# A change to a kernel

A Trainium2 kernel in raw Bass. Each change is traced through the code before it is run; then its result is given, and at the end why.

## The inputs

From the reference program:

~~~python
D_MODEL = 1024
BATCH = 1
SEQ = 512
DEPTH = 2
MEM_LEN = 256
EPS = 1e-6
NEG_INF = -1e30
FORCE_SCORE = 1e4
POOL_WIDTH = D_MODEL // 2
POOL_WINDOWS = (2, 4, 8, 16)
POOL_GROUPS = len(POOL_WINDOWS)
POOL_GROUP_DIM = POOL_WIDTH // POOL_GROUPS
DN_WIDTH = D_MODEL - POOL_WIDTH
DN_HEAD_DIM = 128
DN_HEADS = DN_WIDTH // DN_HEAD_DIM
DN_CONV = 4
DN_CHUNK = 64
A_SIZES = (POOL_WIDTH, DN_WIDTH, DN_WIDTH, DN_WIDTH, DN_WIDTH, DN_HEADS, DN_HEADS)
IN_A_COLS = POOL_WIDTH + 4 * DN_WIDTH + 2 * DN_HEADS
NSA_HEAD_DIM = 64
NSA_HEADS = D_MODEL // NSA_HEAD_DIM
NSA_GROUPS = 4
NSA_REP = NSA_HEADS // NSA_GROUPS
NSA_KV = NSA_GROUPS * NSA_HEAD_DIM
CMP_LEN = 32
CMP_STRIDE = 16
CMP_HIDDEN = 2 * NSA_HEAD_DIM
SLC_LEN = 64
SLC_TOP = 16
WINDOW = 512
NSA_QBLOCK = 32
C_SIZES = (D_MODEL, NSA_KV, NSA_KV, NSA_KV, NSA_KV, NSA_KV, NSA_KV, 3 * NSA_HEADS)
IN_C_COLS = D_MODEL + 6 * NSA_KV + 3 * NSA_HEADS
XA_HEADS = 4
XA_HEAD_DIM = D_MODEL // XA_HEADS
FF_DIM = 4 * D_MODEL
def setup_inputs(seed=0):
    out = dict(first_inputs(seed))
    for name, value in second_inputs(seed + 1).items():
        if name != "x":
            out[name + "_2"] = value
    return out
def setup_inputs(seed=0):
    import zlib
    import numpy as np
    out = dict(_drawn_inputs(seed))
    spreads = {}
    factors = {'c_pe_k': 8.0,
     'xa_ln': 8.0,
     'xa_mem_ln': 4.777,
     'a_q_gain_2': 8.0,
     'a_k_gain_2': 8.0,
     'a_sinks_2': 8.0,
     'b_conv_b_2': 8.0,
     'c_gamma_2': 8.0}
    for name, (base, spread) in spreads.items():
        noise = np.random.default_rng([zlib.crc32(name.encode()), seed]).standard_normal(out[name].shape)
        drawn = base * np.exp(spread * noise) if base else spread * noise
        out[name] = jnp.asarray(drawn.astype(out[name].dtype))
    for name, factor in factors.items():
        out[name] = (out[name] * factor).astype(out[name].dtype)
    return out
~~~

## The kernel

This version passes the check below. Parts that the changes do not touch are left out, as marked.

~~~python
from contextlib import ExitStack
import concourse.bass as bass
from concourse import mybir
F32 = mybir.dt.float32
U32 = mybir.dt.uint32
ALU = mybir.AluOpType
ACT = mybir.ActivationFunctionType
AX = mybir.AxisListType
P = 128
D = 1024
KB = D // P
T1 = 512
META = 16
T2 = T1 + META
MEM = 256
NTW = 256
# ... lines 17 to 69 left out
NORM = {}
def _norm(name, per, groups):
    global _b, _g
    before = list(NORM.values())[-1]["group0"] if NORM else 0
# ... lines 74 to 112 left out
def build(nc, x_dram, mem_in, meta_in, w_tiles, w_narrow, w_cmp, consts, pick_halves, params, out, stop=None):
    ctx = ExitStack()
    with ctx:
        def sb(name, shape, dt=F32):
            return ctx.enter_context(nc.sbuf_tensor(name, shape, dt))
        def sem(name):
            return ctx.enter_context(nc.semaphore(name))
        resid = sb("resid", [P, KB, T2])
        xn = sb("xn", [P, KB * T2])
        ring = [sb(f"ring{j}", [P, KB, NTW]) for j in range(2)]
        Z = sb("Z", [P, 32 * T2])
        AUX = sb("AUX", [P, 20 * T2])
        SCR = sb("SCR", [P, 12 * T2])
# ... lines 126 to 128 left out
        tiny = sb("tiny", [P, 288])
        PL = ctx.enter_context(nc.psum_tensor("PL", [P, 4, 512], F32))
        PX = ctx.enter_context(nc.psum_tensor("PX", [P, 4, 512], F32))
# ... lines 132 to 137 left out
        def blocks(buf, T, at=0, n=None):
            n = (buf.shape[1] // T - at) if n is None else n
            return buf[:, at * T:(at + n) * T].rearrange("p (b t) -> p b t", t=T)
        Z1, Z2 = blocks(Z, T1, 0, 32), blocks(Z, T2, 0, 32)
        X1, X2 = blocks(xn, T1, 0, 8), blocks(xn, T2, 0, 8)
        A1, A2 = blocks(AUX, T1, 0, 20), blocks(AUX, T2, 0, 20)
        S2 = blocks(SCR, T2, 0, 12)
        res1 = resid[:, :, META:T2]
        ident = K("ident")
        sq_buf, std_buf = S2[:, 4:8], S2[:, 8:10]
        acc_buf = S2[:, 0, :]
# ... lines 149 to 155 stand in the diff
        cmp_in = sem("cmp_in")
# ... lines 157 to 179 left out
        tab_done = sem("tab_done")
# ... lines 181 to 195 left out
        wq_sq, wq_sum, wq_root, wq_row, wq_vps, wq_v, wq_tab = (
# ... lines 197 to 205 stand in the diff
        ml_d, ml_exp, ml_kq, ml_p, ml_acc, ml_sb, ml_den, ml_out = (
# ... lines 207 to 225 left out
        N_S, N_BANK = 4, 3
        Sbuf = [SCR[:, 512 * j:512 * (j + 1)] for j in range(N_S)]
# ... lines 228 to 230 left out
        pt_bank = [PX[:, 3, :], PL[:, 1, :], PL[:, 3, :]]
# ... lines 232 to 244 left out
        padded_cmp = AUX[:, 8192:9344]
        gates = AUX[:, 9344:9536].rearrange("p (i g) -> p i g", i=4)
        gate_rows = AUX[:, 9536:10048]
        cPT = [AUX[0:64, 512 * j:512 * (j + 1)] for j in range(2)]
        cmp_m, cmp_s = tiny[:, 216:224], tiny[:, 224:232]
        NCMP = 31
        NSA = [("cmp", 0)]
        for _pr in range(8):
            for _a, _b in ((3, 0), (2, 1)):
                for _br in range(2):
                    NSA += [("job", _pr, _i, _e, _br) for _i in (_a, _b) for _e in range(2)]
# ... lines 256 to 268 stand in the diff
            g, blk, swp = pr // 2, (12, 16)[br], (14, 18)[br]
            return (blk if g % 2 == e else swp) + g // 2
        QUADS = ["xq0", "xo0", "f10", "f20", "c_out", "xq1", "xo1", "f11", "f21",
# ... lines 272 to 276 left out
        HEADS["c_out"] = [(0, 3), (3, 4)]
# ... lines 278 to 308 left out
        def quad_work(name):
            kind, h = quad_kind(name), LIN[name]["T"] // 2
            buf, at = {"Ain": (AUX, 8704), "Aout": (AUX, 6016), "B_in": (AUX, 6016), "B_out": (AUX, 8 * T2 + 5120),
# ... lines 312 to 317 left out
        def x_sum(name, chunk):
# ... lines 319 to 328 left out
            else:
                buf, at = {"xq": (Z, 12288), "xo": (Z, 12288), "f1": (AUX, 0), "c_out": (xn, 0), "Aout": (Z, 0), "C_out": (AUX, 4480),
# ... lines 331 to 370 left out
        def swap_of(b):
            return 0 if b >= 8 else 1 + b // 4
# ... lines 373 to 413 left out
        nm = [tiny[:, 249 + 8 * j:250 + 8 * j] for j in range(N_S)]
        sm = [tiny[:, 250 + 8 * j:251 + 8 * j] for j in range(N_S)]
        es = [tiny[:, 251 + 8 * j:252 + 8 * j] for j in range(N_S)]
        rc = [tiny[:, 252 + 8 * j:253 + 8 * j] for j in range(N_S)]
# ... lines 418 to 460 left out
        SH = [[SCR[:, 1552 + 256 * e + 128 * j:1680 + 256 * e + 128 * j] for j in range(2)] for e in range(2)]
# ... lines 462 to 474 left out
        HG_STATES = [t for t in HG_OUTPUTS if t[1] < NT2 - 1]
# ... lines 476 to 591 left out
        def _(sp):
            def load(n, j):
# ... lines 594 to 600 stand in the diff
                    sp.wait_ge(lin_done, 4 * i + 2 * j - 2)
                    load(2 * i + j, j)
            s, v = layer_done(len(LAYERS) - 1)
            for b in range(0, KB, 2):
                sp.wait_ge(s, v - 6 + b if s is psum_free else v)
                sp.dma_start(out[:, b:b + 2, :], res1[:, b:b + 2, :]).then_inc(out_sem, 16)
            sp.wait_ge(out_sem, 16 * KB // 2)
        @block.tensor
        def _(pe):
# ... lines 610 to 616 left out
            def norm(name, ready=()):
                src, dst, gain, inv, T = norm_spec(name)
                N = NORM[name]
                G = N["groups"]
# ... lines 621 to 635 left out
                if G == 1:
                    rows, lhs = P, lambda b: K("ones")
                if G > 1:
                    rows, lhs, pick = G, lambda b: K("sum_row", 7 - b // N["per"], 7 - b // N["per"] + G), K("pick")
# ... lines 640 to 727 left out
            def row_spread(name, g):
                N = NORM[name]
                G = N["groups"]
# ... lines 731 to 738 left out
            def attention(name):
# ... lines 740 to 749 left out
                def turn(n):
                    job, J = jobs[n], J0 + n
                    pe.wait_ge(sc_nrm, J + 1)
                    if J >= N_BANK:
                        pe.wait_ge(pt_sb, J - N_BANK + 1)
                    nq = job["nq"]
                    for c, (k0, kn, _) in enumerate(job["chunks"]):
                        mm = pe.transpose(pt_bank[J % N_BANK][0:kn, P * c:P * c + nq], Sbuf[J % N_S][0:nq, k0:k0 + kn],
                                          ident[0:nq, 0:nq])
                    mm.then_inc(pt_ps, 1)
                def values(n):
                    job, J = jobs[n], J0 + n
                    G = G0 + job["group"]
# ... lines 763 to 795 left out
                def turned(i):
                    blk, c = (8, 4)[i // 4], i % 4
                    if i >= 2:
                        pe.wait_ge(kv_sb, i - 1)
                    for h in range(H4):
                        mm = pe.transpose(PX[:, 1 + 2 * (i % 2), P * h:P * h + P], A1[:, blk + h, P * c:P * c + P], ident)
                    mm.then_inc(kv_ps, 1)
# ... lines 803 to 1003 left out
            def nsa():
# ... lines 1005 to 1048 left out
                for u in range(C_FIRST):
# ... lines 1050 to 1066 left out
                        gate_projection()
                    if u >= 12:
# ... lines 1069 to 1083 stand in the diff
                    ps = sc_bank[n % 3]
                    if unit[-1] >= 3:
                        pe.wait_ge(na_max, unit[-1] - 2)
                    if NSA[n][0] == "cmp":
                        pr = NSA[n][1]
                        arrived(pr)
                        for i in range(4):
                            mm = pe.matmul(ps[:, 64 * i:64 * i + 64], Z1[:, pr, P * i:P * i + P],
                                           ck[:, pr // 2].rearrange("p e n -> p (e n)"), start=True, stop=True)
                        mm.then_inc(na_s, 1)
                        return
                    for n in unit:
                        _, pr, i, e, br = NSA[n]
# ... lines 1097 to 1111 stand in the diff
                        return
# ... lines 1113 to 1143 stand in the diff
                quadrants(n + "_in", prepared=n)
                L = LIN[n + "_z"]
                def gate_part(u, k0, k1):
# ... lines 1147 to 1150 left out
                    for k in range(k0, k1):
                        for c, a, e in halves(T2):
                            mm = pe.matmul(PL[:, 2 * h + c, 0:e - a], ring[t % 2][:, k, P * h:P * h + P], X2[:, k, a:e],
# ... lines 1154 to 1208 left out
                def turn(m):
                    nq, k0, k1 = w_span(m // 4)
                    pe.wait_ge(wa_nrm, N_W * i + m + 1)
                    if m:
                        pe.wait_ge(wa_pt, N_W * i + m)
                    for c, a in enumerate(range(k0, k1, P)):
                        kn = min(P, k1 - a)
                        for h in range(4):
                            mm = pe.transpose(PL[0:kn, c, nq * h:nq * h + nq], wS[m % 3][0:nq, h, P * c:P * c + kn],
                                              ident[0:nq, 0:nq])
                    mm.then_inc(wa_tps, 1)
                def values(m):
                    q_tile, g = m // 4, m % 4
                    nq, k0, k1 = w_span(q_tile)
                    pe.wait_ge(wa_pt, N_W * i + m + 1)
                    if m >= 2:
                        pe.wait_ge(wa_oc, N_W * i + m - 1)
                    for c, a in enumerate(range(k0, k1, P)):
                        kn = min(P, k1 - a)
                        pairs = wPT[m % 2][0:kn, c, 0:4 * nq].rearrange("p (x e t) -> p e x t", x=2, e=2)
                        for e in range(2):
                            mm = pe.matmul(PL[half(e), 2 + m % 2, 0:2 * nq].rearrange("p (x t) -> p x t", x=2),
                                           vdup[0:kn, a // P, g, 0:64], pairs[:, e], start=c == 0, stop=a + P >= k1)
                    mm.then_inc(wa_o, 1)
# ... lines 1233 to 1471 left out
        def _(act):
            own = [0]
            def step(ins):
                own[0] += 1
                ins.then_inc(act_step, 1)
                act.wait_ge(act_step, own[0])
# ... lines 1478 to 1489 left out
            def prepared_square(name, b):
                host, src, T = PREPARED_IN[name], norm_spec(name)[0], norm_spec(name)[-1]
# ... lines 1492 to 1498 stand in the diff
                        act.wait_ge(norm_sq_used, N["block0"])
# ... lines 1500 to 1506 stand in the diff
                    act.wait_ge(norm_sq_used, N["block0"] + b - 4)
                sq = sq_buf[:, (N["block0"] + b) % 4, 0:T] if b else acc_buf[:, 0:T]
                act.activation(sq, src[b], ACT.Square).then_inc(norm_sq, 1)
            def joined_squares(b):
# ... lines 1511 to 1516 left out
                for x in range(2):
# ... lines 1518 to 1521 left out
                    act.activation(sq, res1[:, b, :], ACT.Square,
                                   scale=Q("final_ln", b, b + 1) if x else 1.0).then_inc(norm_sq, 1)
            def final_root():
                N = NORM["final"]
                act.wait_ge(norm_sq_used, N["block0"] + 8)
                act.activation(factors("final"), PX[:, 1, :], ACT.Sqrt, scale=1.0 / D, bias=K("eps", 0, 1)).then_inc(norm_std, 1)
            def norm_root(name):
# ... lines 1529 to 1532 left out
                rows = P if N["groups"] == 1 else N["groups"]
# ... lines 1534 to 1548 left out
            def first_product(name, g):
# ... lines 1550 to 1553 left out
                act.activation(quad_work(name)[2 + n % 2], quad_bank(name, "m1"), ACT.Copy).then_inc(qd_c, 1)
# ... lines 1555 to 1574 left out
            def root(name):
                N, T = NORM[name], norm_spec(name)[-1]
                G = N["groups"]
# ... lines 1578 to 1583 left out
                def exps(n):
                    job, J = jobs[n], J0 + n
                    nq, b = job["nq"], J % N_S
                    act.wait_ge(sc_max, J + 1)
                    src, scale = sc_bank[J % N_BANK], job["scale"]
                    if J >= N_S:
                        act.wait_ge(pt_ps, J - N_S + 1)
                    act.activation(Sbuf[b][0:nq, 0:job["nk"]], src[0:nq, 0:job["nk"]], ACT.Exp, scale=scale,
                                   bias=nm[b][0:nq], accum_out=sm[b][0:nq]).then_inc(sc_exp, 1)
# ... lines 1593 to 1655 left out
                def turned(i):
                    c = i % 4
                    act.wait_ge(kv_ps, i + 1)
                    if i % 4 == 0:
                        act.wait_ge(norm_done, NORM["dn_qk"]["group0"] + (4 if i == 0 else 8))
                    for h in range(H4):
                        ins = act.activation((vtm, ktm)[i // 4][:, c, h, :], PX[:, 1 + 2 * (i % 2), P * h:P * h + P], ACT.Copy,
                                             scale=(beC, kdC)[i // 4][:, c, h:h + 1])
                    ins.then_inc(kv_sb, 1)
# ... lines 1665 to 1687 left out
            def memory(l, ready):
# ... lines 1689 to 1691 left out
                for j in range(2):
                    for q in range(2):
                        ps = t_step()
                        act.activation(xvt[:, j, 512 * q:512 * q + 512], ps, ACT.Copy).then_inc(t_sb, 1)
                attention(f"mem{l}")
                quadrants(f"xo{l}")
            def nsa(ready):
                norm("c", ready)
                for b in range(4):
# ... lines 1701 to 1710 left out
                    act.activation(strided[64:128, x, :, g + 1, :], every(Z1[64:128, 8 + b, :], 1), ACT.Copy).then_inc(t_sb, 1)
# ... lines 1712 to 1722 left out
                for n in range(8):
                    ps = t_step()
                    act.activation((vpad_s, vpad_w)[n // 4][:, n % 4, :, 64:128], ps[:, 0:256].rearrange("p (g c) -> p g c", g=4),
                                   ACT.Copy).then_inc(t_sb, 1)
# ... lines 1727 to 1732 left out
                    if n == 5:
                        ps = t_step()
                        for e in range(2):
                            r = slice(32 * e, 32 * e + 32)
                            ins = act.activation(cv[r, :, 64 * e:64 * e + 64], ps[r, 0:256].rearrange("p (g c) -> p g c", g=4),
                                                 ACT.Copy)
                        ins.then_inc(t_sb, 1)
                t_step()
                act.wait_ge(na_rows, 1)
                act.activation(gate_rows[0:48, :], gate_rows[0:48, :], ACT.Sigmoid).then_inc(t_sb, 1)
                for blk in (14, 18):
                    for b in range(2):
                        ps = t_step()
                        act.activation(Z1[:, blk + b, :], ps, ACT.Copy).then_inc(t_sb, 1)
                ps = t_step()
                step(act.activation(gates, ps[:, 0:192].rearrange("p (i g) -> p i g", i=4), ACT.Copy))
# ... lines 1749 to 1778 stand in the diff
                norm(n, ready)
# ... lines 1780 to 1787 left out
                act.activation(pair(qk_rows, T2), psb(PX[0:20], w_pair("sum", 0), T2), ACT.Sqrt, scale=1.0 / 64,
                               bias=K("eps", 0, 1)[0:20]).then_inc(wq_root, 1)
# ... lines 1790 to 1796 stand in the diff
                    d = vdup[:, 2 * x:2 * x + 2, :, :].rearrange("p k g c -> p (k g) c")
                    src = PX[:, at + x, :].rearrange("p (n c) -> p n c", c=64)
                    ins = act.activation(d[:, :, 0:64], src, ACT.Copy)
# ... lines 1800 to 1802 left out
                act.activation(vdup[0:META, 4, :, 0:64], src, ACT.Copy).then_inc(wq_v, 1)
# ... lines 1804 to 1810 left out
                act.activation(w_rs[0:META, 4, :], PX[0:META, at, 80:100], ACT.Copy, scale=-0.125).then_inc(wq_rs, 1)
                open_gate(1)
                open_gate(2)
                for x in range(2):
                    act.wait_ge(wq_kn, 2 * i + x + 1)
                    act.dma_start(keyp[64:128, 2 * x, 1, :], Z2[0:64, 8 + x, :]).then_inc(key_half[x], 16)
                    act.dma_start(keyp[0:64, 2 * x + 1, 0, :], Z2[64:128, 8 + x, :]).then_inc(key_half[x], 16)
                    act.activation(keyp[0:64, 2 * x, 0, :], Z2[0:64, 8 + x, :], ACT.Copy)
                    act.activation(keyp[64:128, 2 * x + 1, 1, :], Z2[64:128, 8 + x, :], ACT.Copy).then_inc(wq_kd, 1)
                for u in range(3, 8):
                    open_gate(u)
                def exps(m):
                    nq, k0, k1 = w_span(m // 4)
                    j = m % 3
                    act.wait_ge(wa_max, N_W * i + m + 1)
                    act.activation(w_es[j][0:nq], w_es[j][0:nq], ACT.Exp)
                    for h in range(4):
                        S = wS[j][0:nq, h, 0:k1 - k0]
                        ins = act.activation(S, S, ACT.Exp, scale=-1.0, bias=w_nm[j][0:nq, h:h + 1],
                                             accum_out=w_sm[j][0:nq, h:h + 1])
                    ins.then_inc(wa_exp, 1)
                def turned(m):
                    nq, k0, k1 = w_span(m // 4)
                    act.wait_ge(wa_tps, N_W * i + m + 1)
                    if m >= 2:
                        act.wait_ge(wa_o, N_W * i + m - 1)
                    for c, a in enumerate(range(k0, k1, P)):
                        kn = min(P, k1 - a)
                        ins = act.activation(wPT[m % 2][0:kn, c, 0:4 * nq], PL[0:kn, c, 0:4 * nq], ACT.Copy)
                    ins.then_inc(wa_pt, 1)
                def outputs(m):
# ... lines 1842 to 1845 left out
                    act.activation(Z2[:, 12 + 2 * g:14 + 2 * g, P * q_tile:P * q_tile + nq], src, ACT.Copy).then_inc(wa_oc, 1)
# ... lines 1847 to 1912 left out
            def hgrn(ready):
# ... lines 1914 to 1922 left out
                for n, (j, q) in enumerate(CV_STEPS):
                    w = min(P, T2 - P * j)
                    act.wait_ge(vt_ps, 20 + n + 1)
                    act.activation(vt_c[0:w, j, 512 * q:512 * q + 512], PX[0:w, 2 + n % 2, :], ACT.Copy).then_inc(vt_sb, 1)
# ... lines 1927 to 1936 left out
                def output(h, c):
                    w = min(P, T2 - P * c)
                    m = HG_OUTPUTS.index((h, c))
                    act.wait_ge(hg_o, m + 1)
                    act.activation(Z2[:, h, P * c:P * c + w], PL[:, 1 + 2 * (m % 2), 0:w], ACT.Copy).then_inc(hg_osb, 1)
                def keys_turned(h):
                    act.wait_ge(hg_kt, h + 1)
                    act.activation(kTt[h % 2], PX[:, 2, :].rearrange("p (c t) -> p c t", c=4), ACT.Copy).then_inc(hg_ktsb, 1)
# ... lines 1945 to 1961 left out
                for m in range(30, 40):
                    output(*HG_OUTPUTS[m])
# ... lines 1964 to 1969 left out
                quadrants("C_out")
# ... lines 1971 to 1977 stand in the diff
            act.sem_inc(psum_free, 2)
            for k, layer in enumerate(LAYERS):
# ... lines 1980 to 1997 left out
        def _(dve):
# ... lines 1999 to 2002 left out
            def step(ins):
                counted(ins)
                dve.wait_ge(dve_step, own[0])
            ntab = [0]
# ... lines 2007 to 2043 left out
            def norm(name):
                src, dst, gain, inv, T = norm_spec(name)
                N = NORM[name]
                rows = P if N["groups"] == 1 else N["groups"]
# ... lines 2048 to 2054 stand in the diff
                if N["groups"] == 1:
                    dve.wait_ge(norm_rows, rooted(name))
# ... lines 2057 to 2115 left out
            def weight_sums(name, t, part):
                L, w, (s1, s2, s4) = LIN[name], ring[t % 2], w_sum(name, t % 2)
                a11, a21, a12, a22 = (w[:, j::2, P * i:P * i + P] for j in range(2) for i in range(2))
                if part == 0:
                    dve.wait_ge(ring_in[t % 2], ((L["tile0"] + t) // 2 + 1) * 16)
                    dve.wait_ge(lin_done, 2 * (L["tile0"] + t) - 2)
                    counted(dve.tensor_tensor(s1, a21, a22, ALU.add))
                    counted(dve.tensor_tensor(a21, a11, a21, ALU.subtract))
                    dve.wait_ge(dve_step, own[0] - 1)
                    counted(dve.tensor_tensor(s2, s1, a11, ALU.subtract))
                else:
                    dve.wait_ge(dve_step, own[0])
                    dve.tensor_tensor(s4, a12, s2, ALU.subtract).then_inc(qd_s, 1)
# ... lines 2129 to 2253 left out
                    freed(dve.tensor_tensor(hi[:, low], hi[:, low] if kind == "add" else u_high, m["m4"], ALU.subtract))
# ... lines 2255 to 2258 left out
            def attention(name):
                jobs, J0, G0 = JOBS[name], job0[name], group0[name]
                def bias_max(n):
                    job, J = jobs[n], J0 + n
# ... lines 2263 to 2266 left out
                    dve.tensor_scalar(nm[b][0:nq], mx[b][0:nq], -job["scale"], None, ALU.mult).then_inc(sc_max, 1)
                def normalise(n):
                    job, J = jobs[n], J0 + n
                    nq, nk, b = job["nq"], job["nk"], J % N_S
                    dve.wait_ge(sc_exp, J + 1)
                    step(dve.reciprocal(rc[b][0:nq], sm[b][0:nq]))
                    S = Sbuf[b][0:nq, 0:nk]
                    dve.tensor_scalar(S, S, rc[b][0:nq], 1.0, ALU.mult, ALU.mult).then_inc(sc_nrm, 1)
                def output(n):
                    job, J = jobs[n], J0 + n
                    if not job["last"]:
                        return
                    G = G0 + job["group"]
                    dve.wait_ge(pv_done, J + 1)
                    for e, o in enumerate(job["outs"]):
                        ins = dve.tensor_copy(o, PL[:, 2 * (G % 2), P * e:P * e + job["nq"]])
                    ins.then_inc(o_done, 1)
# ... lines 2284 to 2299 left out
            def nsa():
                norm("c")
                at = per["delta"] + per["mem0"] + 16
                def projected(u, bank):
                    dve.wait_ge(lin_done, 2 * LIN["c_in"]["tile0"] + u + 1)
                    from_psum("c_in", Z1[:, C_ORDER[u], :], PL[:, bank, :])
                for u in range(C_FIRST):
                    projected(u, 2 * (u % 2))
                    if u == 12:
                        dve.wait_ge(t_ps, at + 1)
                        dve.tensor_tensor(gate_rows[0:48, :], PX[0:48, at % 4, :], factors("c")[0:48], ALU.mult).then_inc(na_rows, 1)
                dve.wait_ge(t_sb, per["delta"] + per["mem0"] + per["nsa"])
# ... lines 2312 to 2329 stand in the diff
                                                           groups(sc_bank[n % 3][:, 0:256])[:, :, e, :], ALU.mult, ALU.add)
                        step(ins)
                        step(dve.tensor_reduce(cmp_m, S.rearrange("p (i n) -> p i n", n=32), AX.X, ALU.max))
                        dve.tensor_tensor(S.rearrange("p (i n) -> p i n", n=32), S.rearrange("p (i n) -> p i n", n=32),
                                          cmp_m.rearrange("p (i n) -> p i n", n=1).broadcast_to([P, 8, 32]),
# ... lines 2335 to 2382 stand in the diff
                sums_tail("c_out", 0, (3, 4))
                quadrants("c_out")
            def delta():
# ... lines 2386 to 2418 left out
                for u in range(LIN["a_in"]["units"]):
# ... lines 2420 to 2434 left out
                    if u == 14:
                        rows = std_buf[0:8, 1, 0:T1]
# ... lines 2437 to 2517 left out
            def window(i):
# ... lines 2519 to 2521 left out
                def scaled_residual(t):
                    f, g = factors("final"), norm_spec("final")[2]
                    if t == 2:
                        dve.wait_ge(norm_std, rooted("final"))
                        dve.reciprocal(f, f).then_inc(norm_rows, 1)
# ... lines 2527 to 2539 left out
                if i == 0:
# ... lines 2541 to 2547 stand in the diff
                    dve.tensor_tensor(Z2[:, b, :], Z2[:, b, :], tmp, ALU.add).then_inc(wq_rope, 1)
                dve.wait_ge(wq_root, i + 1)
                dve.reciprocal(qk_rows, qk_rows).then_inc(wq_row, 1)
# ... lines 2551 to 2585 left out
                def normalise(m):
                    nq, k0, k1 = w_span(m // 4)
                    j = m % 3
                    dve.wait_ge(wa_exp, N_W * i + m + 1)
                    step(dve.tensor_tensor(w_sm[j][0:nq], w_sm[j][0:nq], w_es[j][0:nq], ALU.add))
                    step(dve.reciprocal(w_rc[j][0:nq], w_sm[j][0:nq]))
                    for h in range(4):
                        S = wS[j][0:nq, h, 0:k1 - k0]
                        ins = dve.tensor_scalar(S, S, w_rc[j][0:nq, h:h + 1], None, ALU.mult)
                    ins.then_inc(wa_nrm, 1)
# ... lines 2596 to 2785 left out
            def hgrn():
# ... lines 2787 to 2904 left out
                for u in range(5, 8):
                    copy_out("C_z", u)
                    if u == 5:
                        dve.wait_ge(norm_std, rooted("C_o"))
                        rows = std_buf[0:8, N["index"] % 2, 0:T]
                        dve.reciprocal(rows, rows).then_inc(norm_rows, 1)
# ... lines 2911 to 2961 left out
        def _(pool):
# ... lines 2963 to 2969 stand in the diff
                    q_tile, g = m // 4, m % 4
# ... lines 2971 to 2989 left out
            def norm_spread(name):
                i, T = SPREADS.index(name), norm_spec(name)[-1]
                rows = std_buf[0:8, NORM[name]["index"] % 2, 0:T]
                pool.wait_ge(norm_rows, rooted(name))
                pool.dma_start(norm_scratch[8 * i:8 * i + 8, 0:T], rows).then_inc(spread_out, 16)
# ... lines 2995 to 3009 left out
            if "nsa" in LAYERS:
# ... lines 3011 to 3013 left out
                nc.gpsimd.memset(vpad_s, 0.0)
# ... lines 3015 to 3020 stand in the diff
            for i in range(2):
# ... lines 3022 to 3127 left out
~~~

## The check

Each version is built for the chip and then run in the instruction-level simulator with its race detector on. The run must end, and the outputs must be finite and agree with the reference within bounds. A version can fail by a data race, a semaphore race, a deadlock, NaN or inf, wrong values, a read of memory that it has not written, or a refusal by the build. The simulator fills memory that was never written with NaN and refuses most reads of bytes that still belong to an earlier tile.

## Change 1, to the kernel above

~~~diff
--- before.py
+++ after.py
@@ -149,7 +149,7 @@
         final_acc = std_buf[:, NORM["A0"]["index"] % 2, :]
         both_gains = tiny[:, 280:288]
         meta_sq = tiny[:, 0:8 * META].rearrange("p (b t) -> p b t", b=8)
-        x_in = [sem(f"x_in{j}") for j in range(4)]
+        act_in = [sem(f"act_in{j}") for j in range(4)]
         first_in, par_in, dn_rows = sem("first_in"), sem("par_in"), sem("dn_rows")
         io_in = sem("io_in")
         mem_sem = sem("mem_sem")
@@ -197,9 +197,9 @@
             sem(n) for n in ("wq_sq", "wq_sum", "wq_root", "wq_row", "wq_vps", "wq_v", "wq_tab"))
         wq_cos, wq_rope, wq_tps, wq_rs, wq_kbc, wq_kn, wq_kd, wq_z = (
             sem(n) for n in ("wq_cos", "wq_rope", "wq_tps", "wq_rs", "wq_kbc", "wq_kn", "wq_kd", "wq_z"))
-        swap_in, key_half = [sem(f"swap_in{j}") for j in range(3)], [sem(f"key_half{x}") for x in range(2)]
-        na_rows, na_s, na_max, na_exp, na_nrm, na_tps, na_pt, na_v, na_done = (
-            sem(n) for n in ("na_rows", "na_s", "na_max", "na_exp", "na_nrm", "na_tps", "na_pt", "na_v", "na_done"))
+        key_half = [sem(f"key_half{x}") for x in range(2)]
+        na_rows, na_s, na_max, na_exp, na_inv, na_cmp, na_nrm, na_pd, na_tps, na_pt, na_v, na_done = (
+            sem(n) for n in ("na_rows", "na_s", "na_max", "na_exp", "na_inv", "na_cmp", "na_nrm", "na_pd", "na_tps", "na_pt", "na_v", "na_done"))
         wa_s, wa_max, wa_exp, wa_nrm, wa_tps, wa_pt, wa_o, wa_oc, wa_out = (
             sem(n) for n in ("wa_s", "wa_max", "wa_exp", "wa_nrm", "wa_tps", "wa_pt", "wa_o", "wa_oc", "wa_out"))
         conv_done, conv_act = sem("conv_done"), sem("conv_act")
@@ -256,13 +256,30 @@
                 if _a == 3 and _pr < 7:
                     NSA.append(("cmp", _pr + 1))
         NSA_JOB = [sum(t[0] == "job" for t in NSA[:n]) for n in range(len(NSA))]
+        NSA_ENTRY = [n for n, t in enumerate(NSA) if t[0] == "job"]
         NSA_GROUPS = [(pr, i) for pr in range(8) for i in (3, 0, 2, 1)]
         NSA_UNITS = [(n,) if t[0] == "cmp" else (n, n + 1) for n, t in enumerate(NSA) if t[0] == "cmp" or t[3] == 0]
-        PTpair = [SCR[:, 512 * (N_S + j):512 * (N_S + j + 1)] for j in range(4)]
+        N_JS, N_PT = 8, 4
+        jobS = [buf[:, c:c + 512] for buf, a in ((SCR, 0), (SCR, 1024), (AUX, 1024), (SCR, 9 * T2)) for c in (a, a + 512)]
+        cmpS = [SCR[:, 9 * T2 + 1024 + 256 * j:9 * T2 + 1280 + 256 * j] for j in range(2)]
+        PTpair = [SCR[:, 2048 + 512 * j:2560 + 512 * j] for j in range(N_PT)]
+        job_nm, job_sm, job_rc = (tiny[:, 8 * x:8 * x + 8] for x in range(3))
         CMP_AT = [NSA.index(("cmp", pr)) for pr in range(8)]
         C_FIRST = 14
-        Q_SLOTS = list(range(8)) + [8 + 5 * j for j in range(16)]
-        Q_PART = {at: (C_FIRST + n // 4, n % 4) for n, at in enumerate(Q_SLOTS)}
+        Q_PART = {1 + 9 * n // 8: (C_FIRST + n // 8, n % 8) for n in range(48)}
+        def nsa_rows(n):
+            return cmpS[NSA[n][1] % 2] if NSA[n][0] == "cmp" else jobS[NSA_JOB[n] % N_JS]
+        def turned_by_dve(n):
+            return NSA[n][0] == "job" and NSA[n][3:] == (1, 0)
+        def nsa_bank(n):
+            return PL[:, 1, :] if NSA[n][0] == "job" and NSA[n][3] else PX[:, 3, :]
+        def nsa_copied(n):
+            who = turned_by_dve(n)
+            return na_pd if who else na_pt, sum(turned_by_dve(q) == who for q in range(n + 1))
+        def nsa_before(n):
+            upper = NSA[n][0] == "job" and NSA[n][3] == 1
+            same = [q for q in range(n) if (NSA[q][0] == "job" and NSA[q][3] == 1) == upper]
+            return same[-1] if same else None
         def nsa_group(pr, i):
             return NSA_GROUPS.index((pr, i))
         def nsa_keys(pr, e, br):
@@ -594,7 +611,7 @@
                 sp.dma_start(ring[j][:], w_tiles[bass.ds(n, 1)].rearrange("a p (k n) -> (a p) k n", k=KB)
                              ).then_inc(ring_in[j], 16)
             load(0, 0)
-            sp.wait_ge(x_in[3], 16)
+            sp.wait_ge(act_in[3], 16)
             load(1, 1)
             with sp.Fori(1, last_tile // 2) as i:
                 for j in range(2):
@@ -1069,15 +1086,14 @@
                         for b in range(2):
                             swapped((12, 16)[u - 12] + b)
                 gates_turned()
-                def query_quarter(u, part):
+                def query_part(u, k):
                     L, t = LIN["c_in"], u // 2
-                    if part == 0:
+                    if k == 0:
                         pe.wait_ge(ring_in[t % 2], ((L["tile0"] + t) // 2 + 1) * 16)
                         pe.wait_ge(psum_free, u0 + u + 2)
-                    for k in (2 * part, 2 * part + 1):
-                        mm = pe.matmul(PL[:, 3, :], ring[t % 2][:, k, P * (u % 2):P * (u % 2) + P], X1[:, k, :],
-                                       start=k == 0, stop=k == KB - 1)
-                    if part == 3:
+                    mm = pe.matmul(PL[:, 3, :], ring[t % 2][:, k, P * (u % 2):P * (u % 2) + P], X1[:, k, :],
+                                   start=k == 0, stop=k == KB - 1)
+                    if k == KB - 1:
                         mm.then_inc(lin_done, 1)
                 def scores(unit):
                     n = unit[0]
@@ -1097,15 +1113,17 @@
                         pe.matmul(sc_bank[n % 3][:, 0:P * (i + 1)], Z1[half(e), pr, P * i:P * i + P],
                                   Z1[half(e), nsa_keys(pr, e, br), 0:P * (i + 1)], start=True, stop=True).then_inc(na_s, 1)
                 def turn(n):
-                    pe.wait_ge(na_nrm, n + 1)
-                    if n >= 2:
-                        pe.wait_ge(na_pt, n - 1)
+                    S, bank = nsa_rows(n), nsa_bank(n)
+                    if nsa_before(n) is not None:
+                        pe.wait_ge(*nsa_copied(nsa_before(n)))
                     if NSA[n][0] == "cmp":
+                        pe.wait_ge(na_cmp, NSA[n][1] + 1)
                         for i in range(4):
-                            mm = pe.transpose(pt_bank[n % 2][0:64, P * i:P * i + P], Sbuf[n % N_S][:, 64 * i:64 * i + 64], ident)
+                            mm = pe.transpose(bank[0:64, P * i:P * i + P], S[:, 64 * i:64 * i + 64], ident)
                     else:
+                        pe.wait_ge(na_nrm, NSA_JOB[n] + 1)
                         for j in range(NSA[n][2] + 1):
-                            mm = pe.transpose(pt_bank[n % 2][:, P * j:P * j + P], Sbuf[n % N_S][:, P * j:P * j + P], ident)
+                            mm = pe.transpose(bank[:, P * j:P * j + P], S[:, P * j:P * j + P], ident)
                     mm.then_inc(na_tps, 1)
                 def values(unit):
                     if NSA[unit[0]][0] == "cmp":
@@ -1113,31 +1131,31 @@
                     _, pr, i, e, br = NSA[unit[0]]
                     g, G = pr // 2, nsa_group(pr, i)
                     o = PL[:, 2 * (G % 2), 0:P]
-                    pe.wait_ge(na_pt, unit[1] + 1)
+                    for n in unit:
+                        pe.wait_ge(*nsa_copied(n))
                     if br == 0:
                         if G >= 2:
                             pe.wait_ge(na_done, G - 1)
-                        pe.wait_ge(na_pt, CMP_AT[pr] + 1)
+                        pe.wait_ge(*nsa_copied(CMP_AT[pr]))
                         pe.matmul(o, cv[0:64, g, :], cPT[pr % 2][:, P * i:P * i + P], start=True, stop=False)
                     for j in range(i + 1):
                         for e, n in enumerate(unit):
                             mm = pe.matmul(o[half(e)], (vpad_s, vpad_w)[br][:, j, g, 64:128],
-                                           PTpair[NSA_JOB[n] % 4][:, P * j:P * j + P], start=False, stop=br == 1 and j == i)
+                                           PTpair[NSA_JOB[n] % N_PT][:, P * j:P * j + P], start=False, stop=br == 1 and j == i)
                     mm.then_inc(na_v, 2)
                 pe.wait_ge(t_sb, nt[0])
                 pe.wait_ge(psum_free, u0 + 2 + C_FIRST)
                 scores(NSA_UNITS[0])
-                for k in range(len(NSA_UNITS) + 2):
+                for k in range(len(NSA_UNITS) + 3):
+                    if 2 <= k < len(NSA_UNITS) + 2:
+                        for n in NSA_UNITS[k - 2]:
+                            turn(n)
                     if k + 1 < len(NSA_UNITS):
                         scores(NSA_UNITS[k + 1])
-                    for n in (NSA_UNITS[k] if k < len(NSA_UNITS) else ()):
-                        if n in Q_PART:
-                            query_quarter(*Q_PART[n])
-                    if 1 <= k <= len(NSA_UNITS):
-                        for n in NSA_UNITS[k - 1]:
-                            turn(n)
-                    if k >= 2:
-                        values(NSA_UNITS[k - 2])
+                    if k >= 3:
+                        values(NSA_UNITS[k - 3])
+                    if k in Q_PART:
+                        query_part(*Q_PART[k])
                 quadrants("c_out", [(na_done, 31)], source=(na_done, 0, 4))
             def window(i):
                 n = f"A{i}"
@@ -1492,7 +1510,7 @@
                 N = NORM[name]
                 if b == 0:
                     if name == "a":
-                        act.wait_ge(x_in[0], 16)
+                        act.wait_ge(act_in[0], 16)
                     else:
                         act.wait_ge(lin_done, 2 * LIN[host]["tile0"] + 1)
                     if N["block0"]:
@@ -1500,7 +1518,7 @@
                     if name[:3] == "mem":
                         act.wait_ge(mem_sem, 16 * (int(name[3]) + 1))
                 if name == "a":
-                    act.wait_ge(x_in[b // 2], 16)
+                    act.wait_ge(act_in[b // 2], 16)
                 elif name[:2] not in ("me", "xa"):
                     act.wait_ge(psum_free, evacuated(host) - 7 + b)
                 if b >= 5:
@@ -1749,30 +1767,33 @@
                 act.activation(gates[:, 0, 0:46:3], gates[:, 0, 0:46:3], ACT.Identity, scale=K("cmp_any", 0, 1)
                                ).then_inc(t_sb, 1)
                 def exps(n):
-                    S = Sbuf[n % N_S]
+                    S = nsa_rows(n)
                     act.wait_ge(na_max, n + 1)
                     if NSA[n][0] == "cmp":
-                        act.activation(S[:, 0:256], S[:, 0:256], ACT.Exp, scale=0.125).then_inc(na_exp, 1)
+                        act.activation(S, S, ACT.Exp, scale=0.125).then_inc(na_exp, 1)
                         return
-                    S = S[:, 0:P * (NSA[n][2] + 1)]
-                    act.activation(S, S, ACT.Exp, scale=-1.0, bias=nm[n % N_S], accum_out=sm[n % N_S]).then_inc(na_exp, 1)
+                    S, j = S[:, 0:P * (NSA[n][2] + 1)], NSA_JOB[n] % N_JS
+                    act.activation(S, S, ACT.Exp, scale=-1.0, bias=job_nm[:, j:j + 1], accum_out=job_sm[:, j:j + 1]).then_inc(na_exp, 1)
                 def turned(n):
                     act.wait_ge(na_tps, n + 1)
                     if NSA[n][0] == "cmp":
                         pr = NSA[n][1]
                         if pr >= 2:
                             act.wait_ge(na_v, 16 * (pr - 1))
-                        act.activation(cPT[pr % 2], pt_bank[n % 2][0:64, :], ACT.Copy).then_inc(na_pt, 1)
+                        act.activation(cPT[pr % 2], nsa_bank(n)[0:64, :], ACT.Copy).then_inc(na_pt, 1)
                         return
                     m, w = NSA_JOB[n], P * (NSA[n][2] + 1)
-                    if m >= 4:
-                        act.wait_ge(na_v, m - 3)
-                    act.activation(PTpair[m % 4][:, 0:w], pt_bank[n % 2][:, 0:w], ACT.Copy).then_inc(na_pt, 1)
-                for n in range(len(NSA) + 2):
-                    if n < len(NSA):
-                        exps(n)
-                    if n >= 2:
-                        turned(n - 2)
+                    if m >= N_PT:
+                        act.wait_ge(na_v, m - N_PT + 1)
+                    act.activation(PTpair[m % N_PT][:, 0:w], nsa_bank(n)[:, 0:w], ACT.Copy).then_inc(na_pt, 1)
+                for k in range(len(NSA_UNITS) + 2):
+                    late = [n for n in (NSA_UNITS[k - 2] if k >= 2 else ()) if not turned_by_dve(n)]
+                    early = NSA_UNITS[k] if k < len(NSA_UNITS) else ()
+                    for x in range(2):
+                        for n in early[x:x + 1]:
+                            exps(n)
+                        for n in late[x:x + 1]:
+                            turned(n)
                 quadrants("c_out")
             def window(i, ready):
                 n = f"A{i}"
@@ -1790,7 +1811,7 @@
                 for j, (rows, turned_rows) in enumerate(SWAPS):
                     for q in range(4):
                         to = 32 * (q + 1 - 2 * (q % 2))
-                        act.dma_start(turned_rows[to:to + 32], rows[32 * q:32 * q + 32]).then_inc(swap_in[j], 16)
+                        act.dma_start(turned_rows[to:to + 32], rows[32 * q:32 * q + 32]).then_inc(act_in[j], 16)
                 act.wait_ge(wq_vps, 2 * i + 1)
                 at = w_pair("v", 0)
                 for x in range(2):
@@ -1971,7 +1992,7 @@
             act.dma_start(cst[:, 0:N_FIRST], consts[:, 0:N_FIRST]).then_inc(first_in, 16)
             act.dma_start(par[:], params).then_inc(par_in, 16)
             for j in range(4):
-                act.dma_start(res1[:, 2 * j:2 * j + 2, :], x_dram[:, 2 * j:2 * j + 2, :]).then_inc(x_in[j], 16)
+                act.dma_start(res1[:, 2 * j:2 * j + 2, :], x_dram[:, 2 * j:2 * j + 2, :]).then_inc(act_in[j], 16)
             act.dma_start(cst[:, N_FIRST:N_CONST], consts[:, N_FIRST:N_CONST]).then_inc(io_in, 16)
             act.dma_start(nar[:], w_narrow).then_inc(io_in, 16)
             act.dma_start(resid[:, :, 0:META], meta_in).then_inc(io_in, 16)
@@ -2048,7 +2069,7 @@
                 rs = std_buf[0:rows, N["index"] % 2, 0:T]
                 if name == "a":
                     for b in range(8):
-                        dve.wait_ge(x_in[b // 2], 16)
+                        dve.wait_ge(act_in[b // 2], 16)
                         prepare(name, b)
                 dve.wait_ge(norm_std, rooted(name))
                 dve.reciprocal(rs, rs).then_inc(norm_rows, 1)
@@ -2312,18 +2333,16 @@
                 def groups(x):
                     return x.rearrange("p (i e n) -> p i e n", i=4, e=2)
                 def highest(n):
-                    S = Sbuf[n % N_S]
+                    S = nsa_rows(n)
                     if NSA[n][0] == "job" and NSA[n][2:] == (3, 0, 0):
                         for h in (2 * NSA[n][1], 2 * NSA[n][1] + 1):
                             ins = dve.tensor_scalar(head_tab[h % 4], K("causal_dist"), 8 * SLOPE[h], None, ALU.mult)
-                        ntab[0] += 1
-                        ins.then_inc(tab_done, 1)
-                        dve.wait_ge(tab_done, ntab[0])
+                        step(ins)
                     dve.wait_ge(na_s, n + 1)
-                    if n >= N_S:
-                        dve.wait_ge(na_tps, n - N_S + 1)
                     if NSA[n][0] == "cmp":
-                        S, pr = S[:, 0:256], NSA[n][1]
+                        pr = NSA[n][1]
+                        if pr >= 2:
+                            dve.wait_ge(na_tps, CMP_AT[pr - 2] + 1)
                         for e in range(2):
                             ins = dve.scalar_tensor_tensor(groups(S)[:, :, e, :],
                                                            K("cmp_dist").rearrange("p (i n) -> p i n", i=4), 8 * SLOPE[2 * pr + e],
@@ -2335,48 +2354,59 @@
                                           ALU.subtract).then_inc(na_max, 1)
                         return
                     _, pr, i, e, br = NSA[n]
-                    w = P * (i + 1)
+                    m, w = NSA_JOB[n], P * (i + 1)
+                    j = m % N_JS
+                    if m >= N_JS:
+                        dve.wait_ge(na_tps, NSA_ENTRY[m - N_JS] + 1)
                     dve.tensor_tensor_reduce(S[:, 0:w], head_tab[(2 * pr + e) % 4][:, 384 - P * i:512], sc_bank[n % 3][:, 0:w],
-                                             -0.125, 3e38, ALU.add, ALU.min, nm[n % N_S]).then_inc(na_max, 1)
-                def normalise(n):
-                    S = Sbuf[n % N_S]
+                                             -0.125, 3e38, ALU.add, ALU.min, job_nm[:, j:j + 1]).then_inc(na_max, 1)
+                def inverse_sums(unit):
+                    n = unit[-1]
                     dve.wait_ge(na_exp, n + 1)
                     if NSA[n][0] == "cmp":
                         h = 2 * NSA[n][1]
-                        S = S[:, 0:256].rearrange("p (i n) -> p i n", n=32)
+                        S = nsa_rows(n).rearrange("p (i n) -> p i n", n=32)
                         step(dve.tensor_reduce(cmp_s, S, AX.X, ALU.add))
                         step(dve.reciprocal(cmp_s, cmp_s))
                         c = cmp_s.rearrange("p (i e) -> p i e", e=2)
                         step(dve.tensor_tensor(c, c, gates[:, :, 3 * h:3 * h + 4:3], ALU.mult))
                         dve.tensor_tensor(S, S, cmp_s.rearrange("p (i n) -> p i n", n=1).broadcast_to([P, 8, 32]),
-                                          ALU.mult).then_inc(na_nrm, 1)
+                                          ALU.mult).then_inc(na_cmp, 1)
                         return
-                    _, pr, i, e, br = NSA[n]
-                    at = 3 * (2 * pr + e) + 1 + br
-                    step(dve.reciprocal(rc[n % N_S], sm[n % N_S]))
-                    S = S[:, 0:P * (i + 1)]
-                    dve.tensor_scalar(S, S, rc[n % N_S], gates[:, i, at:at + 1], ALU.mult, ALU.mult).then_inc(na_nrm, 1)
-                def output(n):
-                    if n >= len(NSA) or NSA[n][0] == "cmp" or NSA[n][3:] != (1, 1):
+                    j = NSA_JOB[unit[0]] % N_JS
+                    dve.reciprocal(job_rc[:, j:j + 2], job_sm[:, j:j + 2]).then_inc(na_inv, 1)
+                def turned(n):
+                    if not turned_by_dve(n):
+                        return
+                    m, w = NSA_JOB[n], P * (NSA[n][2] + 1)
+                    dve.wait_ge(na_tps, n + 1)
+                    if m >= N_PT:
+                        dve.wait_ge(na_v, m - N_PT + 1)
+                    dve.tensor_copy(PTpair[m % N_PT][:, 0:w], nsa_bank(n)[:, 0:w]).then_inc(na_pd, 1)
+                def output(unit):
+                    n = unit[-1]
+                    if NSA[n][0] == "cmp" or NSA[n][4] == 0:
                         return
                     _, pr, i, e, br = NSA[n]
                     dve.wait_ge(na_v, NSA_JOB[n] + 1)
                     dve.tensor_copy(A1[:, 4 + pr, P * i:P * i + P], PL[:, 2 * (nsa_group(pr, i) % 2), 0:P]).then_inc(na_done, 1)
-                for n in range(len(NSA) + 6):
-                    if n < len(NSA):
+                for k in range(len(NSA_UNITS) + 4):
+                    for n in (NSA_UNITS[k] if k < len(NSA_UNITS) else ()):
                         highest(n)
-                    if 1 <= n <= len(NSA):
-                        normalise(n - 1)
-                    if n in Q_PART and Q_PART[n][1] == 3:
-                        projected(Q_PART[n][0], 3)
-                    if n >= 6:
-                        output(n - 6)
-                    if n in (100, 101):
-                        weight_sums("c_out", 0, n - 100)
-                    if n == 120:
+                    if 1 <= k <= len(NSA_UNITS):
+                        inverse_sums(NSA_UNITS[k - 1])
+                    for n in (NSA_UNITS[k - 2] if 2 <= k < len(NSA_UNITS) + 2 else ()):
+                        turned(n)
+                    if k >= 4:
+                        output(NSA_UNITS[k - 4])
+                    if k - 1 in Q_PART and Q_PART[k - 1][1] == KB - 1:
+                        projected(Q_PART[k - 1][0], 3)
+                    if k in (58, 59):
+                        weight_sums("c_out", 0, k - 58)
+                    if k == 62:
                         dve.wait_ge(na_done, 24)
                         sums_head("c_out", 0, (0, 3))
-                    if n == 124:
+                    if k == 64:
                         sums_tail("c_out", 0, (0, 3))
                 dve.wait_ge(na_done, 32)
                 sums_head("c_out", 0, (3, 4))
@@ -2541,7 +2571,7 @@
                     step(dve.tensor_scalar(nsink, Q("sinks"), -1.0, None, ALU.mult))
                 def rope(r):
                     b, tmp = ROPED[r], S2[:, r % 2, :]
-                    dve.wait_ge(swap_in[swap_of(b)], 64 * (i + 1))
+                    dve.wait_ge(act_in[swap_of(b)], 64 * (i + 1) + 16)
                     gain = Q("k_gain_s" if b >= 8 else "q_gain_s", i, i + 1)
                     step(dve.scalar_tensor_tensor(tmp, swapped(b), gain, K("sin"), ALU.mult, ALU.mult))
                     dve.wait_ge(wq_cos, 10 * i + r + 1)
@@ -2963,7 +2993,7 @@
             def window(i):
                 pool.wait_ge(wq_tab, i + 1)
                 for r, b in enumerate(ROPED):
-                    pool.wait_ge(swap_in[swap_of(b)], 64 * (i + 1))
+                    pool.wait_ge(act_in[swap_of(b)], 64 * (i + 1) + 16)
                     pool.tensor_tensor(Z2[:, b, :], Z2[:, b, :], cos_k if b >= 8 else cos_q, ALU.mult).then_inc(wq_cos, 1)
                 pool.wait_ge(wq_z, 8 * i + 8)
                 for m in range(N_W):
@@ -3015,6 +3045,12 @@
                 nc.gpsimd.memset(vpad_w, 0.0)
                 nc.gpsimd.memset(strided[:, :, :, 4, 2:32].rearrange("p x l n -> p (x l) n"), 0.0)
                 nc.gpsimd.memset(padded_cmp, 0.0).then_inc(pads, 1)
+                for n in NSA_ENTRY:
+                    _, pr, i, e, br = NSA[n]
+                    m, at = NSA_JOB[n], 3 * (2 * pr + e) + 1 + br
+                    S, j = nsa_rows(n)[:, 0:P * (i + 1)], m % N_JS
+                    pool.wait_ge(na_inv, m // 2 + 1)
+                    pool.tensor_scalar(S, S, job_rc[:, j:j + 1], gates[:, i, at:at + 1], ALU.mult, ALU.mult).then_inc(na_nrm, 1)
             if "mem1" in LAYERS:
                 pool.wait_ge(na_done, 32)
                 pool.dma_start(memx, mem_in).then_inc(mem_sem, 16)
~~~

### Trace

1. The diff in order.
- `x_in` (4) and `swap_in` (3) become `act_in` (4). `na_inv`, `na_cmp` and `na_pd` are added.
- `jobS` (8 rows), `cmpS` (2), `PTpair`, `job_nm/sm/rc` in `tiny[:, 0:24]`, a new `Q_PART`, and bank and copy-count helpers.
- SP waits `act_in[3]`.
- PE: `query_part`, and `turn` and `values` with a schedule by unit.
- ACT: renamed waits, `exps` and `turned` by unit, swaps counted on `act_in`.
- DVE: `highest`, `inverse_sums`, `turned`, `output` by unit. `rope` waits `64 * (i + 1) + 16`.
- Pool: the same swap wait, and the normalising `tensor_scalar`.

2. Semaphore budget and merging. Seven go (4 + 3) and four plus three come, so the total is unchanged. `act_in[j]` takes 16 from x, then four swaps of 16 per window: 80 after window 0 and 144 after window 1. `64 * (i + 1) + 16` gives 80 and 144. Could a swap meet a wait for 16? ACT itself waits `act_in[b // 2]` for every x block before it reaches a window, and DVE's waits stand in norm "a", whose results every later layer needs. The Trainium skill's DMA page says only the full increment means the data landed; each wait asks for the full total. Closed.

3. Space and overlap. SCR has 12*528 = 6336 columns. `jobS`: SCR 0, 512, 1024, 1536; AUX 1024, 1536; SCR 4752, 5264 (to 5776). `cmpS`: 5776..6032 and 6032..6288. `PTpair`: 2048..4096. These are disjoint, and 6288 < 6336. `cPT` is AUX 0..1024, and outputs `A1[:, 4 + pr]` start at AUX 2048, so AUX 1024..2048 lies between. Does SCR 4752 touch `std_buf`? That is `S2[:, 8:10]`, 4224..5280, so slot 1 is overwritten and slot 0 spared. The late `projected` calls may need the factors of norm "c"; its index, and the places of `head_tab` and `w_sum`, are in left-out lines. The printed lines leave this open but show no clash.

4. The order of units. pr has units 9pr+1..9pr+4, then cmp(pr+1) at 9pr+5, then 9pr+6..9pr+9; cmp0 is unit 0 and pr7 ends at 71, so 72 units. Ranges: PE 75 trips, so `values` reaches k=74, unit 71; ACT 74, `turned` reaches 71; DVE 76, `output` reaches 71. Nothing is dropped.

5. Transposes. Banks: cmp and e=0 use PX bank 3, e=1 uses PL bank 1. `nsa_before` splits on e=1 the same way. `nsa_copied` counts entries of the same copier: DVE for e=1, br=0 on `na_pd`, ACT for the rest on `na_pt`. ACT walks `late` in unit order and DVE likewise, so counts match entry order. For entries 1 and 2 (jobs 0 and 1): turn(1) waits `na_pt` 1 (cmp0), turn(2) has no predecessor, and entry 4 waits `na_pd` 1. No overwrite before the copy.

6. Row slots. Job m=8 uses slot 0; DVE waits `na_tps` of `NSA_ENTRY[0] + 1`, meaning PE has read slot 0. That turn waited `na_nrm`, thus Pool's write, thus `na_inv`. The columns of `job_nm`, `job_sm` and `job_rc` are covered by the same chain. `cmpS` waits for the turn of pr-2. Closed by that chain.

7. Pool. For job m it waits `na_inv` m//2+1; DVE increments once per job unit, after `na_exp` of both entries, so S, `job_sm` and `job_rc` are ready. The pair `j:j+2` begins at an even j, so it stays below 8. `gates` was finished before DVE's `t_sb` wait, which precedes every `na_inv`. All operands are SBUF, so the PSUM ban on GpSimd is respected. Each core works on its own partitions. After the loop Pool waits `na_done` 32, as before.

8. PT slots. Job m waits `na_v` m-3. For m=4: at least 1, reached as 2 after unit (0,1); m=5: at least 2. `values` waits both copies and the cmp copy. `cPT` waits `na_v` 16(pr-1), i.e. all jobs of pr-2. Closed.

9. Deadlock. Take unit u, with turn(u) at PE trip u+2. It needs Pool, hence DVE's `inverse_sums` at trip u+1, which follows `highest(u+1)`, whose scores are at PE trip u. DVE `turned(u)` at trip u+2 needs PE trip u+2, after scores(u+2) at PE trip u+1. values(u) at PE trip u+3 with br=0 needs `na_done` of group G-2, whose br=1 unit is u-2 or u-3; its output is at DVE trip u+2 or u+1, fed by values at PE trip u+1. No edge runs backward. For example u=6 (cmp at 5): G=2, unit 3, output at trip 7, values(6) at 9.

10. Queries. Parts of u=14 fall at trips 1..8, u=15 at 10..17, and n=47 at 1+52=53. DVE evacuates at trips 9, 18, ..., 54, and the next part 0 at PE trip 10 waits `psum_free`. Does scores for pr2 arrive in time? cmp2 is unit 14, issued at PE trip 13, after DVE trip 9; cmp7 is unit 59, trip 58, after 54. Satisfied if u=14..19 are pr2..7; the table is left out.

11. Score banks and tail. Scores wait `na_max` unit[-1]-2, freeing the bank three entries back, for both entries. `weight_sums` at 58 follows the last query at 53, so `lin_done` is there. At k=62 `na_done` 24 needs pr5's unit 54, output at trip 58. `x_sum` overwrites xn after the queries have read it.

12. The table `step(ins)` replaces `tab_done`: the wait still covers the second write, and the ScalarE/VectorE queue is strict FIFO per the Trainium skill's PSUM page. No other user of `ntab` is printed.

13. Weighing. No certain fault appears. The riskiest new access is Pool's in-place scaling of `jobS` among ACT, DVE and PE, closed by `na_inv`, `na_nrm` and the `na_tps` wait. The residual doubt is the unseen occupants of SCR 4752.., AUX 1024.. and `tiny[:, 0:24]`. The forecast is a pass.

Verdict before the run: it passes the check (chance of passing: 76 in 100).

### Result

The version passed the check. It also gave the right result on a Trainium2 chip.

## Why change 1 passed

A near version failed with a data race:

~~~text
RaceCondition: Single-core race (core 0)
WRITE(AUX) without proper synchronization with prior op WRITE(AUX) which is DVE instruction #1039, but this WRITE is only synchronized with DVE instructions through #1034.
Prior Instruction I-17704 : DVE TensorCopy wait:S[na_v]>=8 out=[dt.float32@AUX_set+2048:[[10560, 128], [1, 128]]] in=[dt.float32@PL_set+1024:[[2048, 128], [1, 128]]]  update:S[na_done]++1
[cut]
~~~

From that version to this one:

~~~diff
--- before.py
+++ after.py
@@ -260,8 +260,8 @@
         NSA_GROUPS = [(pr, i) for pr in range(8) for i in (3, 0, 2, 1)]
         NSA_UNITS = [(n,) if t[0] == "cmp" else (n, n + 1) for n, t in enumerate(NSA) if t[0] == "cmp" or t[3] == 0]
-        N_JS, N_PT = 8, 6
-        jobS = [SCR[:, 512 * j:512 * (j + 1)] for j in range(4)] + [AUX[:, 1024 + 512 * j:1536 + 512 * j] for j in range(4)]
-        cmpS = [AUX[:, 3072 + 256 * j:3328 + 256 * j] for j in range(2)]
-        PTpair = [SCR[:, 2048 + 512 * j:2560 + 512 * j] for j in range(4)] + [AUX[:, 3584 + 512 * j:4096 + 512 * j] for j in range(2)]
+        N_JS, N_PT = 8, 4
+        jobS = [buf[:, c:c + 512] for buf, a in ((SCR, 0), (SCR, 1024), (AUX, 1024), (SCR, 9 * T2)) for c in (a, a + 512)]
+        cmpS = [SCR[:, 9 * T2 + 1024 + 256 * j:9 * T2 + 1280 + 256 * j] for j in range(2)]
+        PTpair = [SCR[:, 2048 + 512 * j:2560 + 512 * j] for j in range(N_PT)]
         job_nm, job_sm, job_rc = (tiny[:, 8 * x:8 * x + 8] for x in range(3))
         CMP_AT = [NSA.index(("cmp", pr)) for pr in range(8)]
~~~

The change moves job rows into AUX beside the attention outputs, and that is where it could most easily have broken. `output` writes `A1[:, 4 + pr, P * i:P * i + P]`, so group outputs fill AUX from 2048 upward and must survive until `c_out`. Here `jobS` takes only AUX 1024 to 2048, above `cPT`; the other six rows lie in SCR, four at 0 to 2048 and two from `9 * T2`, and `cmpS` ends at 6288 of 6336.

In the near version, `jobS[6]` was AUX 2048 to 2560, `cmpS` began at 3072 and `PTpair[4]` at 3584, all inside the outputs. Its message names the DVE copy to AUX+2048 with `na_v` at least 8: pr 0, i 0, from PL bank 2, at DVE trip 8. Job 14 takes slot 6 next, in trip 9, so the second writer is likely DVE's own `tensor_tensor_reduce` for it, which no wait orders after that copy. The message does not name it.

Ordering alone would not have helped: job 14 would overwrite a finished output. The deciding rule, from the code, is that a work slot may not share bytes with a result still to be read. The message supplies the ordering fault.

The trace in hindsight. The forecast was right. Step 3 decided it: "outputs `A1[:, 4 + pr]` start at AUX 2048, so AUX 1024..2048 lies between", the layout that separates this version from the near one. Step 2 is too wide: "`act_in[j]` takes 16 from x, then four swaps of 16 per window" holds for j 0 to 2; `swap_of` gives only those, so `act_in[3]` stays at 16. Step 9 is loose in one place: an output at DVE trip u+1 is fed by values at PE trip u, not u+1 (for u=6, unit 3 at trip 6), which is earlier and leaves its conclusion standing. The other counts hold when redone.

Step 3 left `std_buf` slot 1 and unseen buffers open, step 10 the table `C_ORDER`, and step 12 other `ntab` users. The passing run settles these for the simulator, and the chip gave the right result. Step 13 ranked Pool's scaling as riskiest; the near run failed on the layout instead.

To carry over. When scratch slots move into a buffer that also collects results, list each slot's column range against every result range and its lifetime, not only against other scratch; reuse waits on the slot do not protect a result stored in the same bytes.
